# A change to a kernel

A Trainium2 kernel in Tile. Each change is traced through the code before it is run; then its result is given, and at the end why.

## The inputs

From the reference program:

~~~python
D_MODEL = 1024
BATCH = 1
SEQ = 256
DEPTH = 2
F32 = jnp.float32
CTX_LEN = 256
GRID_W = 64
HEAD_DIM = 64
GROUP_WIDTH = D_MODEL // 4
BLOCK = 128
NORM_EPS = 1e-6
ROPE_BASE = 10000.0
SWA_HEADS = GROUP_WIDTH // HEAD_DIM
SWA_KV_HEADS = SWA_HEADS // 2
WINDOW = 128
RET_HEADS = GROUP_WIDTH // HEAD_DIM
RET_CHUNK = 128
DIFF_HEADS = GROUP_WIDTH // HEAD_DIM
DIFF_DIM = HEAD_DIM // 2
LRU_WIDTH = GROUP_WIDTH
LRU_BLOCKS = 4
LRU_BLOCK = LRU_WIDTH // LRU_BLOCKS
CONV_WIDTH = 4
LRU_C = 8.0
D_FF = 2816
N_EXPERTS = 8
TOP_K = 2
D_FF_EXPERT = 3584
PROJ_WIDTHS = (
    SWA_HEADS * HEAD_DIM, SWA_KV_HEADS * HEAD_DIM, SWA_KV_HEADS * HEAD_DIM,
    RET_HEADS * HEAD_DIM, RET_HEADS * HEAD_DIM, RET_HEADS * HEAD_DIM, RET_HEADS * HEAD_DIM,
    DIFF_HEADS * 2 * DIFF_DIM, DIFF_HEADS * 2 * DIFF_DIM, DIFF_HEADS * HEAD_DIM,
    LRU_WIDTH, LRU_WIDTH)
D_IN = sum(PROJ_WIDTHS)
kernel_name = 'hybrid_parallel_heads_dit_block'
~~~

The reference program's inputs, by name, type and shape:

~~~text
x: float32 [1, 256, 1024]
c: float32 [1, 1024]
ctx: float32 [1, 256, 1024]
c_ctx: float32 [1024]
w_ada: float32 [2, 1024, 6144]
b_ada: float32 [2, 6144]
g_norm1: float32 [2, 1024]
g_norm2: float32 [2, 1024]
w_in: float32 [2, 1024, 2816]
w_out: float32 [2, 1024, 1024]
attn_sink: float32 [2, 4]
ret_decay_logit: float32 [2, 2, 4]
ret_gn: float32 [2, 256]
diff_lambda: float32 [2, 4, 32]
diff_gn: float32 [2, 256]
conv_w: float32 [2, 4, 256]
conv_b: float32 [2, 256]
lru_wa: float32 [2, 2, 4, 64, 64]
lru_ba: float32 [2, 2, 256]
lru_wx: float32 [2, 2, 4, 64, 64]
lru_bx: float32 [2, 2, 256]
lru_lambda: float32 [2, 2, 256]
ffn_w1: float32 [1, 1024, 2816]
ffn_w3: float32 [1, 1024, 2816]
ffn_w2: float32 [1, 2816, 1024]
moe_router: float32 [1, 1024, 8]
moe_w1: float32 [1, 8, 1024, 3584]
moe_w3: float32 [1, 8, 1024, 3584]
moe_w2: float32 [1, 8, 3584, 1024]
final_norm: float32 [1024]
~~~

## The kernel

This version passes the check below. Parts that the changes do not touch are left out, as marked.

~~~python
import math
from contextlib import ExitStack, nullcontext
import numpy as np
import concourse.bass as bass
import concourse.tile as tile
from concourse import mybir
F32 = mybir.dt.float32
F32R = mybir.dt.float32r
I32 = mybir.dt.int32
U32 = mybir.dt.uint32
AF = mybir.ActivationFunctionType
ALU = mybir.AluOpType
AX = mybir.AxisListType
PSUM = bass.MemoryType.PSUM
P = 128
D = 1024
KT = D // P
NL = 256
NT = 512
HD = 64
WINDOW = 128
EPS = 1e-6
FF = 2816
NF = FF // P
HF = NF // 2
NE = 8
FE = 3584
NCH = FE // 512
CAPS = ((128,), (128, 64), (128,), (128,), (64,), (64,), (64,), (64,))
SHORT = ((64,), (128, 64), (128,), (64,), (64,), (64,), (64,), (64,))
ORDER = ((0, 7), (4, 3), (1, 1), (4, 4), (1, 1), (5, 4), (1, 1), (5, 3), (2, 7), (6, 1), (1, 1), (6, 4), (1, 1),
         (6, 2), (3, 7), (7, 2), (1, 1), (7, 3), (1, 1), (7, 2))
ORDER_SHORT = ((0, 3), (1, 1), (0, 3), (2, 1), (0, 1), (3, 2), (1, 1), (3, 3), (2, 1), (3, 2), (4, 1), (1, 1), (4, 3),
               (2, 1), (4, 3), (1, 1), (5, 3), (2, 1), (5, 3), (1, 1), (5, 1), (6, 2), (2, 1), (6, 3), (1, 1), (6, 2),
               (7, 1), (2, 1), (7, 3), (1, 1), (7, 1), (2, 1), (7, 2))
OVER = tuple(sum(c) for c in CAPS)
def paired(caps):
    return caps == (64,)
NEG = -1e30
GELU_C = math.sqrt(2.0 / math.pi)
_LC = {}
# ... lines 42 to 50 left out
NCST = _off
_TA = {n: i * P for i, n in enumerate(("ident", "ones", "half", "r64", "r32"))}
NTA = P * len(_TA)
_TR = {n: i * P for i, n in enumerate(("iota", "iota64", "fold"))}
NTR = P * len(_TR)
NTS = P + 32
_TM = {"ma": 0, "mb": P, "cosA": 256, "sinA": 512, "cosR": 768, "sinR": 1024, "cosD": 1280, "sinD": 1536}
NTM = 1792
TICKS = (((0,) * 8, 0, 1, 1), ((0,) * 8, 0, 1, 2))
class Net:
    def __init__(self, ctx, tc, I, out):
# ... lines 62 to 64 left out
        self.const = ctx.enter_context(tc.tile_pool(name="const", bufs=1))
        self.cst = self.const.tile([P, NCST], F32, name="cst")
        self.tab = self.const.tile([P, NTA], F32, name="tab")
        self.X = self.const.tile([P, KT, NT], F32, name="X")
        self.mod = [self.const.tile([P, 48, 2], F32, name=f"mod{l}") for l in range(2)]
        self.amp = [[self.const.tile([P, KT, 2], F32, name=f"amp{l}{i}") for i in range(2)] for l in range(2)]
        self.sc = self.const.tile([P, KT, 32], F32, name="sc")
# ... lines 72 to 82 left out
    def acopy(self, o, i):
        self.nc.scalar.activation(o, i, AF.Copy)
    def nm(self, s):
        self.uid += 1
        return f"{s}_{self.uid}"
    def c(self, name, l=0, i=None, n=1):
        o, w = _LC[l, name]
        return self.cst[:, o:o + w] if i is None else self.cst[:, o + i:o + i + n]
    def t(self, name, n=P):
        if name in _TR:
            return self.tabr[:, _TR[name]:_TR[name] + n]
        return self.tab[:, _TA[name]:_TA[name] + n]
    def stile(self, tag, dt, base, i):
        n = self.nr[i]
        self.nr[i] += 1
        more = self.extra[1 + i] if self.extra else 0
        own = n % (base + more) >= base
        pool, bufs, t = (self.extra[0], more, tag + "x") if own else (self.stream, base, tag)
        return pool, dict(tag=t, bufs=bufs)
    def dq(self):
        self.ndq += 1
        return self.nc.scalar if self.ndq <= 8 and self.ndq % 2 else self.nc.sync
    def raw(self, src, n=2048):
        if self.ring:
            t = self.ring[self.nr[0] % len(self.ring)]
            self.nr[0] += 1
        else:
            pool, kw = self.stile("raw", F32, 3, 0)
            t = pool.tile([P, 2048], F32, name=self.nm("raw"), **kw)
        self.dq().dma_start(t[:, :n], src)
        return t
    def wtile(self, name):
        pool, kw = self.stile("w", F32R, 3, 1)
        return pool.tile([P, 2048], F32R, name=self.nm(name), **kw)
# ... lines 117 to 133 left out
    def weights(self, src, n=2048, step=1024):
        return self.split(self.raw(src, n), n, step)
    def to_parts(self, hi, lo, src):
        self.nc.scalar.activation(hi, src, AF.Copy)
        return self.nc.vector.tensor_sub(lo, src, hi.bitcast(F32))
    def mm3(self, out, lhi, llo, rhi, rlo, first, last):
        mm = self.nc.tensor.matmul
        mm(out, llo, rhi, start=first, stop=False)
        mm(out, lhi, rlo, start=False, stop=False)
        mm(out, lhi, rhi, start=False, stop=last)
    def silu_c(self):
        nc = self.nc
        nc.vector.memset(self.sc, 0.0)
        cc = self.c("c")
        th = self.const.tile([P, 16], F32, name="thc")
        nc.scalar.activation(th, cc, AF.Tanh, scale=0.5)
        nc.vector.scalar_tensor_tensor(th, th, 1.0, cc, ALU.add, ALU.mult)
        nc.vector.tensor_scalar(self.sc[:, :, 0:2], th.rearrange("p (k s) -> p k s", s=2), 0.5, None, ALU.mult)
    def scratch(self, pool, bufs):
        return lambda name: pool.tile([P, 512], F32, tag="t", name=self.nm(name), bufs=bufs)
    def ada(self, l, g, scratch):
        nc = self.nc
        st = {}
        def step(k):
            if k == 0:
                st["ps"] = self.ps.tile([P, 512], F32, tag="ada", name=self.nm("ada"), bufs=1)
            w = self.raw(self.I["ada"][l, g, k])
            for j in range(4):
                nc.tensor.matmul(st["ps"][32 * j:32 * j + 32, :], self.sc[:, k, :], w[:, j * 512:(j + 1) * 512],
                                 start=k == 0, stop=k == KT - 1)
        def last():
            sb = scratch()("adas")
            nc.scalar.activation(sb, st["ps"], AF.Copy)
            pt = self.ps.tile([P, 512], F32, tag="tp", name=self.nm("adat"))
# ... lines 168 to 181 left out
    def ada_first(self, b, scratch):
        nc = self.nc
        ps = self.ps.tile([P, 512], F32, tag="ada", name=self.nm("ada"), bufs=1)
# ... lines 185 to 191 left out
        pt = self.ps.tile([P, 512], F32, tag="tp", name=self.nm("adat"))
        for c in range(4):
            nc.tensor.transpose(pt[:, c * P:(c + 1) * P], sb[:, c * P:(c + 1) * P], self.t("ident"))
        r = self.const.tile([P, 4, 2], F32, tag="rs", name=self.nm("adar"), bufs=2)
# ... lines 196 to 203 left out
    def tick(self, n=1):
        for _ in range(n):
            if self.bg:
                self.bg.pop(0)()
    def mcol(self, l, i, k, s):
        return self.mod[l][:, i * 8 + k, s:s + 1]
    def squares(self, k, n, pool):
        nc = self.nc
        sq = pool("nsq" if k else "nacc")
        nc.scalar.activation(sq[:, :n], self.X[:, k, :n], AF.Square)
        if k:
            nc.vector.tensor_add(self.acc[:, :n], self.acc[:, :n], sq[:, :n])
        else:
            self.acc = sq
    def rstd(self, n, pool):
        return self.inv_rms(self.acc, n, 1.0 / D, 1, pool)
    def inv_rms(self, sq, n, scale, halves, pool):
# ... lines 221 to 224 left out
        pc = self.ps.tile([P, 512], F32, tag="tp", name=self.nm("nms"))
        for t in range(nt):
            nc.tensor.matmul(pc[:, t * halves:(t + 1) * halves], sq[:, t * P:(t + 1) * P], cols, start=True, stop=True)
        r = self.const.tile([P, 8], F32, tag="rs", name=self.nm("rs"), bufs=2)
        nc.scalar.activation(r[:, :nt * halves], pc[:, :nt * halves], AF.Sqrt, bias=self.c("eps"), scale=scale)
        nc.vector.reciprocal(r[:, :nt * halves], r[:, :nt * halves])
        pr = self.ps.tile([P, 512], F32, tag="tp", name=self.nm("nrb"))
# ... lines 232 to 240 left out
        return pr
    def modulate(self, l, i, n, hhi, hlo, r, k, tmp):
        nc = self.nc
        y = tmp()
        for s in range(n // NL):
            c = slice(s * NL, (s + 1) * NL)
            a, b = self.amp[l][i][:, k, s:s + 1], self.mcol(l, 3 * i, k, s)
            nc.vector.scalar_tensor_tensor(y[:, c], self.X[:, k, c], a, r[:, c], ALU.mult, ALU.mult)
            nc.scalar.activation(hhi[:, k, c], y[:, c], AF.Identity, bias=b)
            nc.vector.scalar_tensor_tensor(hlo[:, k, c], y[:, c], b, hhi[:, k, c].bitcast(F32), ALU.add, ALU.subtract)
    def mixers(self, l, r=None):
# ... lines 252 to 254 left out
        with ExitStack() as cx:
            mp = cx.enter_context(tc.tile_pool(name=f"mix{l}", bufs=1))
            hhi = self.hp.tile([P, KT, NT], F32R, tag="hhi", name=f"hhi{l}")
            hlo = self.hp.tile([P, KT, NT], F32R, tag="hlo", name=f"hlo{l}")
            self.tm = mp.tile([P, NTM], F32, name=f"tm{l}")
            bd = mp.tile([P, 8, P], F32, name=f"bd{l}")
            self.mp = mp
            mk = {"o": lambda: mp.tile([P, KT, NT], F32, tag="o", name=self.nm("o")),
                  "V": lambda: mp.tile([P, 4, 640], F32, tag="V", name=self.nm("V"))}
# ... lines 264 to 301 left out
            def proj(w, i, n):
                hi, lo = w[i]
                ps = self.ps.tile([P, 512], F32, tag="mm", name=self.nm("pp"))
                for k in range(KT):
                    s = slice(k * P, (k + 1) * P)
                    self.mm3(ps[:, :n], hi[:, s], lo[:, s], hhi[:, k, :n], hlo[:, k, :n], k == 0, k == KT - 1)
                return ps
            def pair(j, n):
                w = self.weights(I["win"][l, j])
                self.tick(TICKS[l][0][j])
                return [proj(w, i, n) for i in range(2)]
# ... lines 313 to 328 left out
            ohi = self.hp.tile([P, KT, NT], F32R, tag="hhi", name=f"ohi{l}")
            olo = self.hp.tile([P, KT, NT], F32R, tag="hlo", name=f"olo{l}")
            for k in range(KT):
                self.to_parts(ohi[:, k, :nq], olo[:, k, :nq], o[:, k, :nq])
            for j in range(4):
                w = self.weights(I["wout"][l, j])
                for i in range(2):
                    m = 2 * j + i
                    hi, lo = w[i]
                    ps = self.ps.tile([P, 512], F32, tag="mm", name=self.nm("po"))
# ... lines 339 to 347 left out
    def vproj(self, l, ch, hhi, hlo):
        nc = self.nc
        mm = nc.tensor.matmul
        pv = [self.ps.tile([P, 512], F32, tag=t, name=self.nm("pv")) for t in ("mm", "mm", "sc", "sc")]
        for k0 in range(0, KT, 2):
            if k0 % 4 == 0:
                w = self.weights(self.I["winv"][l, ch, k0 // 4], 1280, 640)
            V = yield
# ... lines 356 to 363 left out
        for tt in range(4):
            nc.scalar.activation(V[:, tt, ch * 320:(ch + 1) * 320], pv[tt][:, :320], AF.Copy)
        yield
    def residual(self, l, i, m, ps, n):
        for s in range(n // NL):
            sl = slice(s * NL, (s + 1) * NL)
            self.nc.vector.scalar_tensor_tensor(self.X[:, m, sl], ps[:, sl], self.mcol(l, i, m, s),
                                                self.X[:, m, sl], ALU.mult, ALU.add)
    SLOTS = dict(qk=10, a=8, p=5, pt=3, n=3, hn=2)
    def T(self, name, tag="a"):
        return self.mp.tile([P, 520], F32, tag=tag, name=self.nm(name), bufs=self.SLOTS[tag])[:, :512]
    def S(self, name, n=1, bufs=4):
        return self.mp.tile([P, n], F32, tag=f"s{n}", name=self.nm(name), bufs=bufs)
    def softplus_neg(self, out, z, n):
        nc = self.nc
        w = self.mp.tile([P, 5, n], F32, tag="spn", name=self.nm("spn"), bufs=2)
# ... lines 380 to 394 left out
    def small(self, l):
        nc, mp = self.nc, self.mp
        r = {}
        sp2 = mp.tile([P, 2, 4], F32, name=f"sp2{l}")
# ... lines 399 to 402 left out
        hb = mp.tile([P, 8], F32, name=f"hb{l}")
# ... lines 404 to 406 left out
        lg = mp.tile([P, 4, 8], F32, name=f"lg{l}")
# ... lines 408 to 412 left out
        lam = mp.tile([P, 4], F32, name=f"lam{l}")
        dl2 = mp.tile([P, 2, 32], F32, name=f"dl2{l}")
# ... lines 415 to 422 left out
        gn = mp.tile([P, 4], F32, name=f"gn{l}")
# ... lines 424 to 427 left out
    def decay(self, h, lg, dist):
        nc = self.nc
        dpos, dneg, dl = dist
        W = []
# ... lines 432 to 444 left out
    def tmv(self, name):
        return self.tm[:, _TM[name]:_TM[name] + NL]
    def rope(self, ps, n, scale, kind, rot):
        nc = self.nc
        q = self.T("rp", "qk")
        nc.scalar.activation(q[:, :n], ps[:, :n], AF.Copy, scale=scale)
        pr = self.ps.tile([P, 512], F32, tag="tp", name=self.nm("rot"))
        nc.tensor.matmul(pr[:, :NL], self.t(rot), q[:, :NL], start=True, stop=True)
        m = self.T("rm", "n")
        nc.vector.tensor_mul(m[:, :NL], pr[:, :NL], self.tmv("sin" + kind))
        nc.vector.tensor_mul(q[:, :NL], q[:, :NL], self.tmv("cos" + kind))
        nc.vector.tensor_add(q[:, :NL], q[:, :NL], m[:, :NL])
        return q
    def silu_in(self, ps, n):
        nc = self.nc
        g = self.T("sg", "qk")
        nc.scalar.activation(g[:, :n], ps[:, :n], AF.Tanh, scale=0.5)
        nc.vector.scalar_tensor_tensor(g[:, :n], g[:, :n], 1.0, ps[:, :n], ALU.add, ALU.mult)
        return g
    def gelu_in(self, ps, n):
        nc = self.nc
        y, z = self.T("gy"), self.T("gz", "n")
        nc.scalar.activation(y[:, :n], ps[:, :n], AF.Copy)
        nc.scalar.activation(z[:, :n], ps[:, :n], AF.Square)
        nc.vector.tensor_scalar(z[:, :n], z[:, :n], 0.044715, 1.0, ALU.mult, ALU.add)
        nc.vector.tensor_mul(z[:, :n], z[:, :n], y[:, :n])
        nc.scalar.activation(z[:, :n], z[:, :n], AF.Tanh, scale=GELU_C)
        nc.vector.scalar_tensor_tensor(y[:, :n], z[:, :n], 1.0, y[:, :n], ALU.add, ALU.mult)
        return y
    def lru_in(self, l, j, ps):
        nc = self.nc
        xp = self.mp.tile([P, 520], F32, tag="a", name=self.nm("xp"), bufs=self.SLOTS["a"])
# ... lines 477 to 487 left out
    def lru(self, l, j, u, gl, bd, cols, o, full):
# ... lines 489 to 491 left out
        for d in range(2):
            th = []
            for g in range(2):
                ps = self.ps.tile([P, 512], F32, tag="sc", name=self.nm("gate"))
# ... lines 496 to 523 left out
    def head_rstd(self, y, n):
        nc = self.nc
        sq = self.T("hq", "hn")
        nc.scalar.activation(sq[:, :n], y[:, :n], AF.Square)
        return self.inv_rms(sq, n, 1.0 / HD, 2, lambda name: self.T(name, "n"))
    def transpose_p(self, ps, nk):
        nc = self.nc
        out = []
        for i0 in range(0, nk, 2):
            pt = self.ps.tile([P, 512], F32, tag="tp", name=self.nm("ptp"))
# ... lines 534 to 541 left out
    def blocks(self, full):
        return [(0, 0, 4), (P, 0, 4)] + ([(2 * P, NL, 2), (3 * P, NL, 2)] if full else [])
    def pv(self, po, q0, k0, nk, pts, V, vcols):
        for i in range(nk):
            for hd, vcol in enumerate(vcols):
                c = (2 * (i % 2) + hd) * P
                self.nc.tensor.matmul(po[hd * HD:(hd + 1) * HD, q0:q0 + P], V[:, k0 // P + i, vcol:vcol + HD],
                                      pts[i // 2][:, c:c + P], start=i == 0, stop=i == nk - 1)
    def diff(self, l, q, k, V, cols, o, full):
        nc = self.nc
        n = NT if full else NL
        for j in range(2):
            po = self.ps.tile([P, 512], F32, tag="acc", name=self.nm("do"), bufs=1)
            for q0, k0, nk in self.blocks(full):
                w = nk * P
                pw = []
                for h in (2 * j, 2 * j + 1):
                    pm = []
                    mx = self.S("mx", 8, 6)
                    for m in range(2):
                        r = (h % 2) * HD + 32 * m
                        ps = self.ps.tile([P, 512], F32, tag="sc", name=self.nm("ds"))
# ... lines 564 to 583 left out
    def swa(self, l, q, k, V, cols, o, full):
# ... lines 585 to 587 left out
        for j in range(2):
            po = self.ps.tile([P, 512], F32, tag="acc", name=self.nm("ao"), bufs=1)
            r = j * HD
            for bi, (q0, k0, nk) in enumerate(self.blocks(full)):
                w = nk * P
                pw = []
                for h in (2 * j, 2 * j + 1):
                    ps = self.ps.tile([P, 512], F32, tag="sc", name=self.nm("as"))
# ... lines 596 to 614 left out
    def retention(self, l, q, k, g, V, cols, o, full):
# ... lines 616 to 622 left out
        for j in range(2):
            po = self.ps.tile([P, 512], F32, tag="acc", name=self.nm("ro"), bufs=1)
            for h in (2 * j, 2 * j + 1):
                r = (h % 2) * HD
                W = self.decay(h, cols["lg"], dist)
                self.tick(TICKS[l][2])
                for qs, keys in [(0, ((0, 0), (1, 0), (2, 1), (3, 1)))] + ([(NL, ((2, 0), (3, 0)))] if full else []):
                    for i, (kt, tb) in enumerate(keys):
                        if i % 2 == 0:
                            ps = self.ps.tile([P, 512], F32, tag="sc", name=self.nm("rs"))
# ... lines 633 to 646 left out
    def ffn(self, l):
        nc, I = self.nc, self.I
        with self.tc.tile_pool(name="ffn", bufs=1) as fp:
            hhi = self.hp.tile([P, KT, NT], F32R, tag="hhi", name="fhhi")
            hlo = self.hp.tile([P, KT, NT], F32R, tag="hlo", name="fhlo")
# ... lines 652 to 660 left out
            for hf in range(2):
                uhi = fp.tile([P, HF, NT], F32R, tag="uhi", name=f"uhi{hf}")
                ulo = fp.tile([P, HF, NT], F32R, tag="ulo", name=f"ulo{hf}")
                f = 0
                while f < HF:
                    nf = 2 if f == 0 else 1
                    w = [self.weights(I["ffn13"][hf * HF + f + i]) for i in range(nf)]
                    pss = [[self.ps.tile([P, 512], F32, tag=t, name=self.nm("pf")) for t in ("mm", "sc")] for _ in range(nf)]
# ... lines 669 to 675 left out
                    for i in range(nf):
                        u = fp.tile([P, NT], F32, tag="u", name=self.nm("u"), bufs=2)
# ... lines 678 to 682 left out
                for m in range(KT):
                    w = self.weights(I["ffn2"][hf, m], HF * P)
                    ps = self.ps.tile([P, 512], F32, tag=("mm", "sc")[m % 2], name=self.nm("pf2"))
# ... lines 686 to 694 left out
    def route_start(self, l):
        nc, rp = self.nc, self.rp
        st = self.rt = {}
        mk = st["mk"] = lambda name, shape, dt=F32: rp.tile(shape, dt, name=name)
# ... lines 699 to 703 left out
        def step(half):
# ... lines 705 to 708 left out
            pt = self.ps.tile([P, 512], F32, tag="ada", name=self.nm("sht"), bufs=1)
# ... lines 710 to 714 left out
            pb = self.ps.tile([P, 512], F32, tag="ada", name=self.nm("shr"), bufs=1)
# ... lines 716 to 723 left out
    def route_step(self, l, m):
        nc, st = self.nc, self.rt
        x = self.X[:, m, :NL]
        if m == 0:
            st["lg"] = [self.ps.tile([P, 512], F32, tag="tp", name=self.nm("lgt")) for _ in range(2)]
            st["zt"] = [self.ps.tile([P, 512], F32, tag=t, name=self.nm("zt"), bufs=n)
# ... lines 730 to 739 left out
        for tt in range(2):
# ... lines 741 to 743 left out
    def route(self, l):
        nc, st = self.nc, self.rt
        mk = st["mk"]
        tab = st["tab"]
        upper, io8 = tab[:, :P], tab[:, P:P + 8]
        ps = self.ps.tile([P, 512], F32, tag="mm", name=self.nm("rss"))
        for tt in range(2):
            nc.tensor.matmul(ps[:, tt:tt + 1], st["acc"][:, tt * P:(tt + 1) * P], self.t("ones", 1), start=True, stop=True)
        rs = st["rs"] = mk("rrs", [P, 2])
        nc.scalar.activation(rs, ps[:, :2], AF.Sqrt, bias=self.c("eps"), scale=1.0 / D)
        nc.vector.reciprocal(rs, rs)
        M = mk("M", [P, 2, NE])
        gate = mk("gate", [P, 2, NE])
        T2 = range(2)
        lg, mx, fx, w, oh = ([mk(f"{n}{tt}", sh) for tt in T2] for n, sh in (
            ("lgt", [P, NE]), ("mx", [P, 8]), ("fx", [P, 8]), ("w", [P, 4]), ("oh", [P, 2, NE])))
        ix = [mk(f"ix{tt}", [P, 8], U32) for tt in T2]
        for tt in T2:
            nc.vector.scalar_tensor_tensor(lg[tt], st["lg"][tt][:, :NE], rs[:, tt:tt + 1], st["bias"], ALU.mult, ALU.add)
            nc.vector.max(mx[tt], lg[tt])
            nc.vector.max_index(ix[tt], mx[tt], lg[tt])
            nc.vector.tensor_copy(fx[tt], ix[tt])
            nc.vector.tensor_scalar(oh[tt][:, 1], io8, fx[tt][:, 1:2], None, ALU.is_equal)
            nc.vector.scalar_tensor_tensor(M[:, tt], io8, fx[tt][:, 0:1], oh[tt][:, 1], ALU.is_equal, ALU.add)
        ps = self.ps.tile([P, 512], F32, tag="mm", name="cnt")
        MM = M.rearrange("p t e -> p (t e)")
        nc.tensor.matmul(ps[:, 0:16], upper, MM, start=True, stop=True)
        nc.tensor.matmul(ps[:, 16:32], self.t("ones"), MM, start=True, stop=True)
        pm = mk("pm", [P, 2, NE])
        nc.vector.tensor_scalar(pm, M, -4096.0, 4096.0, ALU.mult, ALU.add)
        self.rows(0, M[:, :, 0])
        nc.vector.tensor_add(pm, pm, ps[:, 0:16].rearrange("p (t e) -> p t e", t=2))
        nc.vector.tensor_add(pm[:, 1], pm[:, 1], ps[:, 16:24])
        tot = mk("tot", [P, 2, NE])
        nc.vector.tensor_copy(tot.rearrange("p t e -> p (t e)"), ps[:, 16:32])
        st["top"], st["fx"] = (mx, oh, w), fx
        st["lists"] = tot, pm, gate
        self.spos, self.sgate = ([[v[:, tt, 0:1]] for tt in T2] for v in (pm, gate))
    def rows(self, half, after):
        nc, st = self.nc, self.rt
        late = st["mk"](f"late{half}", [P, 2])
        nc.vector.scalar_tensor_tensor(late, after, 0.0, st["rs"], ALU.mult, ALU.add)
        for tt in range(2):
            xs = self.X[:, 4 * half:4 * half + 4, NL + tt * P:NL + (tt + 1) * P]
            zt = st["zt"][2 * tt + half].rearrange("p (k c) -> p k c", k=4)
            ins = nc.vector.scalar_tensor_tensor(xs, zt, late[:, tt:tt + 1], xs, ALU.mult, ALU.add)
        return ins
    def gates(self):
        nc, st = self.nc, self.rt
        T2 = range(2)
        mx, oh, w = st["top"]
        gate = st["lists"][2]
        for tt in T2:
            nc.vector.tensor_sub(w[tt][:, 0:1], mx[tt][:, 1:2], mx[tt][:, 0:1])
            nc.scalar.activation(w[tt][:, 1:2], w[tt][:, 0:1], AF.Exp)
            nc.vector.tensor_scalar(w[tt][:, 2:3], w[tt][:, 1:2], 1.0, None, ALU.add)
            nc.vector.reciprocal(w[tt][:, 2:3], w[tt][:, 2:3])
            nc.vector.tensor_mul(w[tt][:, 3:4], w[tt][:, 1:2], w[tt][:, 2:3])
            nc.vector.tensor_scalar(oh[tt][:, 0], st["tab"][:, P:P + 8], st["fx"][tt][:, 0:1], w[tt][:, 2:3],
                                    ALU.is_equal, ALU.mult)
            nc.vector.scalar_tensor_tensor(gate[:, tt], oh[tt][:, 1], w[tt][:, 3:4], oh[tt][:, 0], ALU.mult, ALU.add)
    def rank(self):
        nc, st = self.nc, self.rt
        mk, tab = st["mk"], st["tab"]
        io8, low = tab[:, P:P + 8], tab[:, P + 8:P + 16]
        over, short = tab[:, P + 16:P + 24], tab[:, P + 24:P + 32]
        tot, pm, gate = st["lists"]
        key, cmp, rank = mk("key", [P, NE]), mk("cmp", [P, NE, NE]), mk("rank", [P, NE])
        nc.vector.tensor_scalar(key, low, 1e-3, None, ALU.mult)
        ln = mk("len", [P, NE])
        nc.vector.tensor_add(ln, tot[:, 0], tot[:, 1])
        nc.vector.tensor_add(key, key, ln)
        kf = key.unsqueeze(1).to_broadcast([P, NE, NE])
        ke = key.unsqueeze(2).to_broadcast([P, NE, NE])
        nc.vector.tensor_tensor(cmp, kf, ke, ALU.is_gt)
        nc.vector.reduce_sum(rank, cmp, AX.X)
        perm = mk("perm", [P, NE, NE])
        nc.vector.tensor_tensor(perm, rank.unsqueeze(1).to_broadcast([P, NE, NE]),
                                io8.unsqueeze(2).to_broadcast([P, NE, NE]), ALU.is_equal)
        def by_slot(name, v):
            tmp = mk(name + "_t", [P, NE, NE])
            nc.vector.tensor_mul(tmp, perm, v.unsqueeze(1).to_broadcast([P, NE, NE]))
            r = mk(name, [P, NE])
            nc.vector.reduce_sum(r, tmp, AX.X)
            return r
        order = by_slot("order", io8)
        count = by_slot("count", ln)
        self.oi, self.ci = mk("oi", [P, NE], I32), mk("ci", [P, NE + 2], I32)
        nc.vector.tensor_copy(self.oi, order)
        more = mk("more", [P, NE + 2])
        for c, v in ((NE + 1, short), (NE, over)):
            nc.vector.tensor_sub(more[:, :NE], count, v)
            nc.vector.tensor_scalar(more[:, :NE], more[:, :NE], 0.0, None, ALU.max)
            nc.vector.reduce_sum(more[:, c:c + 1], more[:, :NE], AX.X)
        nc.vector.tensor_copy(self.ci, more)
        self.rows(1, self.rt["lists"][1][:, :, 0])
        self.gates()
        for n, v, at in (("sp", pm, self.spos), ("sg", gate, self.sgate)):
            for tt in range(2):
                r = by_slot(f"{n}{tt}", v[:, tt])
                at[tt] += [r[:, q:q + 1] for q in range(1, NE)]
    def places(self, s, base, width):
        nc, mo = self.nc, self.mo
        G = mo.tile([P, 2, P], F32, tag="G", name=self.nm("G"), bufs=2)
        sp = mo.tile([P, 4], F32, tag="spb" if s == 1 else "sp", name=self.nm("spb"),
                     bufs=2 if s == 1 else 3)
        for tt in range(2):
            at = self.spos[tt][s]
            if base:
                nc.vector.tensor_scalar(sp[:, tt:tt + 1], at, float(-base), None, ALU.add)
                at = sp[:, tt:tt + 1]
            nc.vector.tensor_scalar(G[:, tt], self.t("iota" if width == P else "iota64"), at, None, ALU.is_equal)
        return G, sp
    def gather(self, s, base, width, first=False, whole=False):
        nc, mo, aux = self.nc, self.mo, self.aux
        big = "b" if s == 1 else ""
        G, sp = self.places(s, base, width)
        GT = mo.tile([P, NL], F32R, tag="GT" + big, name=self.nm("GT"), bufs=2 if big else 3)
        if whole:
            xs = [mo.tile([P, KT, 64], F32, tag="xn", name=self.nm("xn"), bufs=2)]
        else:
            xs = [mo.tile([P, KT, P], F32R, tag=f"x{i}{big}{width if big else ''}", name=self.nm("xg"),
                          bufs=1 if big else 2) for i in range(2 if width == P else 1)]
        nk = 512 // width
        for part in range(KT // nk):
            pool, tag = (self.hpp, "h") if part and first else (aux, "x")
            px = pool.tile([P, 512], F32, tag=tag, name=self.nm("px"))
            for k in range(nk):
                kk = part * nk + k
                for tt in range(2):
                    nc.tensor.matmul(px[:, k * width:(k + 1) * width], self.X[:, kk, NL + tt * P:NL + (tt + 1) * P],
                                     G[:, tt, :width], start=tt == 0, stop=tt == 1)
            v = px.rearrange("p (k c) -> p k c", k=nk)
            sl = slice(part * nk, (part + 1) * nk)
            if whole:
                self.acopy(xs[0][:, sl], v)
            elif width == P:
                self.to_parts(xs[0][:, sl], xs[1][:, sl], v)
            else:
                self.to_parts(xs[0][:, sl, :64], xs[0][:, sl, 64:], v)
        pt = aux.tile([P, 512], F32, tag="x", name=self.nm("gt"))
        for tt in range(2):
            nc.tensor.transpose(pt[:, tt * P:(tt + 1) * P], G[:, tt], self.t("ident"))
        for tt in range(2):
            nc.tensor.matmul(pt[:, NL:NL + 1], G[:, tt], self.sgate[tt][s], start=tt == 0, stop=tt == 1)
        self.acopy(GT, pt[:, :NL])
        nc.vector.tensor_copy(sp[:, 2:3], pt[:, NL:NL + 1])
        return xs, GT, sp[:, 2:3]
    def combine(self, l, n, y, GT, gc, last=False):
        nc, mo = self.nc, self.mo
        yh = mo.tile([P, 512], F32R, tag="yh", name=self.nm("yh"), bufs=2)
        yl = mo.tile([P, 512], F32R, tag="yl", name=self.nm("yl"), bufs=2)
        nc.scalar.activation(yh, y, AF.Copy, scale=gc)
        nc.vector.scalar_tensor_tensor(yl, y, gc, yh.bitcast(F32), ALU.mult, ALU.subtract)
        for m2 in range(2):
            pool, tag = (self.hpp, "h") if last else (self.aux, "x")
            pc = pool.tile([P, 512], F32, tag=tag, name=self.nm("pc"))
            for i in range(2):
                m = 2 * m2 + i
                ms = slice(m * P, (m + 1) * P)
                nc.tensor.matmul(pc[:, i * NL:(i + 1) * NL], yl[:, ms], GT, start=True, stop=False)
                nc.tensor.matmul(pc[:, i * NL:(i + 1) * NL], yh[:, ms], GT, start=False, stop=True)
            for i in range(2):
                self.residual(l, 5, 4 * n + 2 * m2 + i, pc[:, i * NL:(i + 1) * NL], NL)
    def combine_pair(self, l, y, GT, gc, last=False):
        nc, mo = self.nc, self.mo
        yh = mo.tile([P, 512], F32R, tag="yh", name=self.nm("yh"), bufs=2)
        yl = mo.tile([P, 512], F32R, tag="yl", name=self.nm("yl"), bufs=2)
        nc.scalar.activation(yh, y, AF.Copy, scale=gc)
        nc.vector.scalar_tensor_tensor(yl, y, gc, yh.bitcast(F32), ALU.mult, ALU.subtract)
        for n in range(2):
            r = slice(n * 64, (n + 1) * 64)
            for m2 in range(2):
                pool, tag = (self.hpp, "h") if last else (self.aux, "x")
                pc = pool.tile([P, 512], F32, tag=tag, name=self.nm("pc"))
# ... lines 919 to 925 left out
    def part(self, expert, j, i):
        if isinstance(expert, int) and (j, i) in self.pre:
            return self.pre.pop((j, i))
        return self.raw(self.I["moe"][expert, j, i])
    def up_pair(self, expert, j, kh, x, ps):
        mm = self.nc.tensor.matmul
        ws = [self.part(expert, j, 2 * wi + kh) for wi in range(2)]
        for kk in range(4):
            for wi in range(2):
                mm(ps[64 * wi:64 * wi + 64], x[:, 4 * kh + kk], ws[wi][:, kk * 512:(kk + 1) * 512],
                   start=kh + kk == 0, stop=kh == 1 and kk == 3)
    def hidden_pair(self, a):
        nc, mo = self.nc, self.mo
        pt = self.hpp.tile([P, 512], F32, tag="h", name=self.nm("ht"))
        for i in range(4):
            nc.tensor.transpose(pt[:, i * P:(i + 1) * P], a[:, i * P:(i + 1) * P], self.t("ident"))
        v = pt.rearrange("p (f w c) -> p f w c", f=4, w=2)
        h = mo.tile([P, 4, 64], F32, tag="hn", name=self.nm("hn"), bufs=2)
        nc.scalar.activation(h, v[:, :, 0], AF.Silu)
        nc.vector.tensor_mul(h, h, v[:, :, 1])
        return h
    def down_pair(self, expert, j, h, y):
        mm = self.nc.tensor.matmul
        ws = [self.part(expert, j, 4 + n) for n in range(2)]
        for f in range(4):
            for n in range(2):
                mm(y[64 * n:64 * n + 64], h[:, f], ws[n][:, f * 512:(f + 1) * 512],
                   start=j == 0 and f == 0, stop=j == NCH - 1 and f == 3)
    def up(self, expert, j, wi, kh, blocks, pss):
        mm = self.nc.tensor.matmul
        if kh == 0:
            pss += [self.hpp.tile([P, 512], F32, tag="h", name=self.nm("ph")) for _ in blocks]
        ws = self.split(self.part(expert, j, 2 * wi + kh))
        for ps, (xs, *_) in zip(pss, blocks):
            todo = [(x, i, kk) for x in range(len(xs)) for i in range(2) for kk in range(4) if x + i < 2]
            todo.sort(key=lambda t: (t[2], t[0], -t[1]))
            for x, i, kk in todo:
                mm(ps, xs[x][:, 4 * kh + kk], ws[kk // 2][i][:, kk % 2 * 512:(kk % 2 + 1) * 512],
                   start=kh == 0 and (x, i, kk) == todo[0], stop=kh == 1 and (x, i, kk) == todo[-1])
    def hidden(self, acts):
        nc, mo = self.nc, self.mo
        parts = []
        for a in acts:
            pt = self.hpp.tile([P, 512], F32, tag="h", name=self.nm("ht"))
            hh = mo.tile([P, 4, P], F32R, tag="hh", name=self.nm("hh"), bufs=2)
            if len(a) == 1:
                for i in range(4):
                    nc.tensor.transpose(pt[:, i * P:(i + 1) * P], a[0][:, i * P:(i + 1) * P], self.t("ident"))
                hl = mo.tile([P, 4, P], F32R, tag="hl", name=self.nm("hl"), bufs=2)
                self.to_parts(hh, hl, pt.rearrange("p (f c) -> p f c", f=4))
                parts.append((hh, hl))
            else:
# ... lines 978 to 981 left out
                m = mo.tile([P, 256], F32, tag="nm", name=self.nm("nm"), bufs=1)
# ... lines 983 to 986 left out
        return parts
    def down(self, expert, j, n, parts, y, first, last):
        mm = self.nc.tensor.matmul
        ws = self.split(self.part(expert, j, 4 + n))
        for b, hs in enumerate(parts):
            yn = y(b)
            todo = [(x, i, f) for x in range(len(hs)) for i in range(2) for f in range(4) if x + i < 2]
            todo.sort(key=lambda t: (t[2], t[0], -t[1]))
            for x, i, f in todo:
                mm(yn, hs[x][:, f], ws[f // 2][i][:, f % 2 * 512:(f % 2 + 1) * 512],
                   start=first and (x, i, f) == todo[0], stop=last and (x, i, f) == todo[-1])
    def ytile(self):
        return self.yp.tile([P, 512], F32, tag="y", name=self.nm("y"))
    def slots(self, l, steps, order, caps, base=0, first=False):
        nc, mo = self.nc, self.mo
        state, todo = {}, None
        def start(s):
            if s not in state:
                state[s] = dict(blocks=[self.gather(s, base + b * P, w, first and not state, paired(caps[s]))
                                        for b, w in enumerate(caps[s])])
        def hidden(todo):
            s, j, acts = todo
            return s, j, self.hidden_pair(acts) if paired(caps[s]) else self.hidden(acts)
        def finish(todo, n):
            s, j, parts = todo
            st = state[s]
            if paired(caps[s]):
                if n:
                    return
                if j == 0:
                    st["y"] = self.ytile()
                self.down_pair(order[s], j, parts, st["y"])
                if j == NCH - 1:
                    self.combine_pair(l, st["y"], *st["blocks"][0][1:], last=s == steps[-1][0])
                return
            if len(st["blocks"]) == 1:
                if j == n == 0:
                    st["y"] = [self.ytile() for _ in range(2)]
                self.down(order[s], j, n, parts, lambda b: st["y"][n], j == 0, j == NCH - 1)
                if j == NCH - 1:
                    self.combine(l, n, st["y"][n], *st["blocks"][0][1:], last=s == steps[-1][0])
                return
            ys = []
            def temp(b):
                ys.append(self.ytile())
                return ys[b]
            if j == n == 0:
                st["acc"] = [mo.tile([P, D], F32, tag="yacc", name=self.nm("yacc"), bufs=2) for _ in parts]
            self.down(order[s], j, n, parts, temp, True, True)
            for acc, y, b in zip(st["acc"], ys, st["blocks"]):
                c = acc[:, n * 512:(n + 1) * 512]
                if j == 0:
                    nc.vector.tensor_copy(c, y)
                else:
                    nc.vector.tensor_add(c, c, y)
                if j == NCH - 1:
                    self.combine(l, n, c, *b[1:])
        for i, (s, j) in enumerate(steps):
# ... lines 1045 to 1050 left out
            if paired(caps[s]):
                ps = self.hpp.tile([P, 512], F32, tag="h", name=self.nm("ph"))
# ... lines 1053 to 1057 left out
                a = mo.tile([P, 512], F32, tag="act", name=self.nm("act"), bufs=4)
# ... lines 1059 to 1070 left out
            for ps, b in zip(pss, blocks):
                a = mo.tile([P, 512], F32, tag="act", name=self.nm("act"), bufs=4)
# ... lines 1073 to 1079 left out
            for a, ps, b in zip(acts, pss, blocks):
                if len(b[0]) > 1:
                    nc.vector.tensor_mul(a[0], a[0], ps)
                else:
                    a.append(mo.tile([P, 512], F32, tag="act", name=self.nm("act"), bufs=4))
# ... lines 1085 to 1095 left out
    def experts(self, cx, l, ps):
        nc, tc = self.nc, self.tc
        pool = lambda name, bufs, **kw: cx.enter_context(tc.tile_pool(name=name, bufs=bufs, **kw))
        mo = self.mo = pool("moe", 1, reuse_waits="tile")
        self.extra = (mo, 6, 1)
        mk = lambda tag, bufs, shape, dt: mo.tile(shape, dt, tag=tag, name=self.nm("first"), bufs=bufs)
        mk("G", 2, [P, 2, P], F32)
        mk("GT", 3, [P, NL], F32R)
        mk("sp", 3, [P, 4], F32)
        self.ring = [mo.tile([P, 2048], F32, name=self.nm("raw")) for _ in range(6)]
        self.ring += [self.stream.tile([P, 2048], F32, tag="raw", name=self.nm("raw"), bufs=3) for _ in range(3)]
# ... lines 1107 to 1112 left out
        self.tabr = mo.tile([P, NTR], F32, name="tabr2")
        mk("wx", 1, [P, 2048], F32R)
        nc.sync.dma_start(self.tabr, self.I["tabr"])
        self.rank()
# ... lines 1117 to 1120 left out
        order = {0: 0}
        for s in range(1, NE):
            order[s] = nc.values_load(self.oi[0:1, s:s + 1], engines=[mybir.EngineType.SP], min_val=0, max_val=NE - 1)
        def all_slots(caps, chunks):
            steps = []
            nxt = [0] * NE
            for e, n in chunks:
                steps += [(e, nxt[e] + i) for i in range(n)]
                nxt[e] += n
            assert nxt == [NCH] * NE
            self.pre = dict(pre)
            self.slots(l, steps, order, caps, first=True)
            self.finish()
        long = nc.values_load(self.ci[0:1, NE + 1:NE + 2], min_val=0, max_val=2 * NL)
        with tc.If(long > 0) as c:
            all_slots(CAPS, ORDER)
        with c.Else():
            all_slots(SHORT, ORDER_SHORT)
        more = nc.values_load(self.ci[0:1, NE:NE + 1], min_val=0, max_val=2 * NL)
        with tc.If(more > 0):
            for s in range(NE):
                n = nc.values_load(self.ci[0:1, s:s + 1], min_val=0, max_val=NL)
                with tc.If(n > 0):
                    self.slots(l, [(s, j) for j in range(NCH)], order, ((P,),) * NE, OVER[s])
            self.finish()
    def finish(self):
        nc, mo = self.nc, self.mo
        mk = lambda name: mo.tile([P, 2, NL], F32, tag="act", name=self.nm(name), bufs=4)
        pc = self.ytile()
        for k in range(0, KT, 2):
            sq = mk("fq")
            nc.scalar.activation(sq, self.X[:, k:k + 2, :NL], AF.Square)
            if k == 0:
                d = self.const.tile([P, 8], F32, tag="rs", name=self.nm("rs"), bufs=2)
                nc.scalar.activation(d[:, :1], sq[:, 0, :1], AF.Sqrt)
            for i in range(2):
                nc.tensor.matmul(pc[:, :NL], self.t("ones"), sq[:, i], start=k + i == 0, stop=k + i == KT - 1)
        r = mk("fr")[:, 0]
        nc.scalar.activation(r, pc[:, :NL], AF.Sqrt, bias=self.c("eps"), scale=1.0 / D)
        nc.vector.reciprocal(r, r)
        for k in range(0, KT, 2):
            o = mk("fo")
            for i in range(2):
                nc.vector.scalar_tensor_tensor(o[:, i], self.X[:, k + i, :NL], self.c("final", 0, k + i), r,
                                               ALU.mult, ALU.mult)
            nc.sync.dma_start(self.out[:, k:k + 2], o)
def backbone(ctx, tc, I, out, stop=None, dump=None):
    net = Net(ctx, tc, I, out)
    net.rp = ctx.enter_context(tc.tile_pool(name="route", bufs=1))
    net.stream = ctx.enter_context(tc.tile_pool(name="stream", bufs=2))
    p = ExitStack()
    net.ps = p.enter_context(tc.tile_pool(name="psg", bufs=2, space=PSUM))
    with tc.tile_pool(name="hp", bufs=1) as net.hp:
# ... lines 1174 to 1192 left out
def _feat(v, n):
    return np.ascontiguousarray(np.asarray(v).reshape(n, P).T)
def _constants():
    f = np.float32
    i = np.arange(P)
    tab = np.zeros((P, NTA), f)
    tr = np.zeros((P, NTR), f)
    ts = np.zeros((P, NTS), f)
    tab[:, _TA["ident"]:][:, :P] = np.eye(P)
    tab[:, _TA["ones"]:][:, :P] = 1.0
    tab[:, _TA["half"]:][:, :2] = (i[:, None] // HD) == np.arange(2)[None, :]
    ts[:, :P] = i[:, None] < i[None, :]
    tr[:, _TR["iota"]:][:, :P] = i[None, :]
    for name, d in (("r64", 64), ("r32", 32)):
        r = np.zeros((P, P), f)
        for o in range(P):
            if o % d < d // 2:
                r[o + d // 2, o] = -1.0
            else:
                r[o - d // 2, o] = 1.0
        tab[:, _TA[name]:][:, :P] = r
    tr[:, _TR["iota64"]:][:, :P] = i[None, :] % 64
    tr[:, _TR["fold"]:][:, :64] = i[:, None] % 64 == np.arange(64)[None, :]
    ts[:, P:P + 8] = np.arange(8)
    ts[:, P + 8:P + 16] = [1e7, 700, 600, 500, 400, 300, 200, 100]
    ts[:, P + 16:P + 24] = OVER
    ts[:, P + 24:] = [sum(b) if b != a else 1024 for a, b in zip(CAPS, SHORT)]
    tm = np.zeros((P, NTM), f)
    tm[:, _TM["ma"]:][:, :P] = np.where(i[None, :] <= i[:, None], 0.0, NEG)
    tm[:, _TM["mb"]:][:, :P] = np.where(i[None, :] >= i[:, None], 0.0, NEG)
    def put(name, ang, rep):
        tm[:, _TM["cos" + name]:][:, :NL] = np.tile(np.cos(ang).astype(f).T, (rep, 1))
        tm[:, _TM["sin" + name]:][:, :NL] = np.tile(np.sin(ang).astype(f).T, (rep, 1))
    def axial(dim):
        row = np.repeat(np.arange(NL // 64, dtype=f), 64)
        col = np.tile(np.arange(64, dtype=f), NL // 64)
        n = dim // 4
        inv = (f(10000.0) ** (-np.arange(n, dtype=f) / f(n))).astype(f)
        return np.concatenate([row[:, None] * inv, col[:, None] * inv], axis=-1)
# ... lines 1232 to 1237 left out
    dist = np.stack([np.maximum(dl, 0), np.maximum(-dl, 0), dl], axis=1).astype(f)
    return tab, tr, ts, tm, dist
def layout(inputs):
    a = {k: np.asarray(v) for k, v in inputs.items()}
# ... lines 1242 to 1246 left out
    def put(l, name, v):
        o, w = _LC[l, name]
        cst[:, o:o + w] = v
# ... lines 1250 to 1307 left out
def kernel(**inputs):
# ... lines 1309 to 1312 left out
    for name, v in layout(inputs).items():
        arrays[f"in_{name}"] = v
        I[name] = nc.dram_tensor(f"in_{name}", v.shape, mybir.dt.from_np(v.dtype), kind="ExternalInput").ap()
    out = nc.dram_tensor("out_0", (P, KT, NL), F32, kind="ExternalOutput").ap()
# ... lines 1317 to 1322 left out
~~~

## The check

Each version is built for the chip and then run in the instruction-level simulator with its race detector on. The run must end, and the outputs must be finite and agree with the reference within bounds. A version can fail by a data race, a semaphore race, a deadlock, NaN or inf, wrong values, a read of memory that it has not written, or a refusal by the build. The simulator fills memory that was never written with NaN and refuses most reads of bytes that still belong to an earlier tile. Tile gives a tile its slot at its first write; tiles of one tag take their slots in the order in which the code first writes them, while other ready work may be reordered; a deadlock over slots is found when the kernel is built.

## Change 1, to the kernel above

~~~diff
--- before.py
+++ after.py
@@ -769,16 +769,25 @@
         MM = M.rearrange("p t e -> p (t e)")
         nc.tensor.matmul(ps[:, 0:16], upper, MM, start=True, stop=True)
         nc.tensor.matmul(ps[:, 16:32], self.t("ones"), MM, start=True, stop=True)
+        tot = mk("tot", [P, 2, NE])
+        nc.vector.tensor_copy(tot.rearrange("p t e -> p (t e)"), ps[:, 16:32])
+        ln = mk("len", [P, NE])
+        nc.vector.tensor_add(ln, tot[:, 0], tot[:, 1])
+        long = mk("long", [P, NE + 1])
+        nc.vector.scalar_tensor_tensor(long[:, :NE], ln, 64.0, tab[:, P + 24:P + 32], ALU.is_gt, ALU.mult)
+        nc.vector.reduce_sum(long[:, NE:], long[:, :NE], AX.X)
+        self.long = mk("longi", [P, 1], I32)
+        nc.vector.tensor_copy(self.long, long[:, NE:])
         pm = mk("pm", [P, 2, NE])
         nc.vector.tensor_scalar(pm, M, -4096.0, 4096.0, ALU.mult, ALU.add)
         self.rows(0, M[:, :, 0])
         nc.vector.tensor_add(pm, pm, ps[:, 0:16].rearrange("p (t e) -> p t e", t=2))
         nc.vector.tensor_add(pm[:, 1], pm[:, 1], ps[:, 16:24])
-        tot = mk("tot", [P, 2, NE])
-        nc.vector.tensor_copy(tot.rearrange("p t e -> p (t e)"), ps[:, 16:32])
         st["top"], st["fx"] = (mx, oh, w), fx
-        st["lists"] = tot, pm, gate
-        self.spos, self.sgate = ([[v[:, tt, 0:1]] for tt in T2] for v in (pm, gate))
+        self.rows(1, pm[:, :, 0])
+        st["lists"] = ln, pm, gate
+        self.oi, self.ci = mk("oi", [P, NE], I32), mk("ci", [P, NE + 1], I32)
+        st["by"] = {n: mk(n, [P, NE]) for n in ("sp0", "sp1", "sg0", "sg1")}
     def rows(self, half, after):
         nc, st = self.nc, self.rt
         late = st["mk"](f"late{half}", [P, 2])
@@ -804,14 +813,12 @@
             nc.vector.scalar_tensor_tensor(gate[:, tt], oh[tt][:, 1], w[tt][:, 3:4], oh[tt][:, 0], ALU.mult, ALU.add)
     def rank(self):
         nc, st = self.nc, self.rt
-        mk, tab = st["mk"], st["tab"]
-        io8, low = tab[:, P:P + 8], tab[:, P + 8:P + 16]
-        over, short = tab[:, P + 16:P + 24], tab[:, P + 24:P + 32]
-        tot, pm, gate = st["lists"]
-        key, cmp, rank = mk("key", [P, NE]), mk("cmp", [P, NE, NE]), mk("rank", [P, NE])
+        mk, tab = lambda name, shape: self.mo.tile(shape, F32, tag=name, name=self.nm(name)), st["tab"]
+        io8, low, over = tab[:, P:P + 8], tab[:, P + 8:P + 16], tab[:, P + 16:P + 24]
+        ln, pm, gate = st["lists"]
+        key, rank = mk("key", [P, NE]), mk("rank", [P, NE])
+        cmp = mk("cmp", [P, NE, NE])
         nc.vector.tensor_scalar(key, low, 1e-3, None, ALU.mult)
-        ln = mk("len", [P, NE])
-        nc.vector.tensor_add(ln, tot[:, 0], tot[:, 1])
         nc.vector.tensor_add(key, key, ln)
         kf = key.unsqueeze(1).to_broadcast([P, NE, NE])
         ke = key.unsqueeze(2).to_broadcast([P, NE, NE])
@@ -821,27 +828,25 @@
         nc.vector.tensor_tensor(perm, rank.unsqueeze(1).to_broadcast([P, NE, NE]),
                                 io8.unsqueeze(2).to_broadcast([P, NE, NE]), ALU.is_equal)
         def by_slot(name, v):
-            tmp = mk(name + "_t", [P, NE, NE])
+            tmp = mk("cmp", [P, NE, NE])
             nc.vector.tensor_mul(tmp, perm, v.unsqueeze(1).to_broadcast([P, NE, NE]))
-            r = mk(name, [P, NE])
+            r = st["by"].get(name) or mk(name, [P, NE])
             nc.vector.reduce_sum(r, tmp, AX.X)
             return r
-        order = by_slot("order", io8)
-        count = by_slot("count", ln)
-        self.oi, self.ci = mk("oi", [P, NE], I32), mk("ci", [P, NE + 2], I32)
-        nc.vector.tensor_copy(self.oi, order)
-        more = mk("more", [P, NE + 2])
-        for c, v in ((NE + 1, short), (NE, over)):
-            nc.vector.tensor_sub(more[:, :NE], count, v)
-            nc.vector.tensor_scalar(more[:, :NE], more[:, :NE], 0.0, None, ALU.max)
-            nc.vector.reduce_sum(more[:, c:c + 1], more[:, :NE], AX.X)
-        nc.vector.tensor_copy(self.ci, more)
-        self.rows(1, self.rt["lists"][1][:, :, 0])
-        self.gates()
-        for n, v, at in (("sp", pm, self.spos), ("sg", gate, self.sgate)):
+        nc.vector.tensor_copy(self.oi, by_slot("order", io8))
+        for n, v, at in (("sp", pm, self.spos),):
             for tt in range(2):
                 r = by_slot(f"{n}{tt}", v[:, tt])
                 at[tt] += [r[:, q:q + 1] for q in range(1, NE)]
+        for n, v, at in (("sg", gate, self.sgate),):
+            for tt in range(2):
+                r = by_slot(f"{n}{tt}", v[:, tt])
+                at[tt] += [r[:, q:q + 1] for q in range(1, NE)]
+        more = mk("more", [P, NE + 1])
+        nc.vector.tensor_sub(more[:, :NE], by_slot("count", ln), over)
+        nc.vector.tensor_scalar(more[:, :NE], more[:, :NE], 0.0, None, ALU.max)
+        nc.vector.reduce_sum(more[:, NE:], more[:, :NE], AX.X)
+        nc.vector.tensor_copy(self.ci, more)
     def places(self, s, base, width):
         nc, mo = self.nc, self.mo
         G = mo.tile([P, 2, P], F32, tag="G", name=self.nm("G"), bufs=2)
@@ -881,6 +886,8 @@
                 self.to_parts(xs[0][:, sl], xs[1][:, sl], v)
             else:
                 self.to_parts(xs[0][:, sl, :64], xs[0][:, sl, 64:], v)
+        if first:
+            self.gates()
         pt = aux.tile([P, 512], F32, tag="x", name=self.nm("gt"))
         for tt in range(2):
             nc.tensor.transpose(pt[:, tt * P:(tt + 1) * P], G[:, tt], self.t("ident"))
@@ -1001,6 +1008,10 @@
         nc, mo = self.nc, self.mo
         state, todo = {}, None
         def start(s):
+            if len(self.spos[0]) == 1 and state:
+                self.rank()
+            if s not in order:
+                order[s] = nc.values_load(self.oi[0:1, s:s + 1], engines=[mybir.EngineType.SP], min_val=0, max_val=NE - 1)
             if s not in state:
                 state[s] = dict(blocks=[self.gather(s, base + b * P, w, first and not state, paired(caps[s]))
                                         for b, w in enumerate(caps[s])])
@@ -1113,14 +1124,10 @@
         self.tabr = mo.tile([P, NTR], F32, name="tabr2")
         mk("wx", 1, [P, 2048], F32R)
         nc.sync.dma_start(self.tabr, self.I["tabr"])
-        self.rank()
         ps.close()
         self.yp = pool("yp", 4, space=PSUM, reuse_waits="tile")
         self.hpp = pool("hpp", 3, space=PSUM, reuse_waits="tile")
         self.aux = pool("aux", 1, space=PSUM, reuse_waits="tile")
-        order = {0: 0}
-        for s in range(1, NE):
-            order[s] = nc.values_load(self.oi[0:1, s:s + 1], engines=[mybir.EngineType.SP], min_val=0, max_val=NE - 1)
         def all_slots(caps, chunks):
             steps = []
             nxt = [0] * NE
@@ -1129,10 +1136,12 @@
                 nxt[e] += n
             assert nxt == [NCH] * NE
             self.pre = dict(pre)
-            self.slots(l, steps, order, caps, first=True)
+            lists = self.rt["lists"]
+            self.spos, self.sgate = ([[v[:, tt, 0:1]] for tt in range(2)] for v in lists[1:])
+            self.slots(l, steps, {0: 0}, caps, first=True)
             self.finish()
-        long = nc.values_load(self.ci[0:1, NE + 1:NE + 2], min_val=0, max_val=2 * NL)
-        with tc.If(long > 0) as c:
+        long = nc.values_load(self.long[0:1, 0:1], min_val=0, max_val=NE + 2)
+        with tc.If(long > 2) as c:
             all_slots(CAPS, ORDER)
         with c.Else():
             all_slots(SHORT, ORDER_SHORT)
@@ -1141,7 +1150,7 @@
             for s in range(NE):
                 n = nc.values_load(self.ci[0:1, s:s + 1], min_val=0, max_val=NL)
                 with tc.If(n > 0):
-                    self.slots(l, [(s, j) for j in range(NCH)], order, ((P,),) * NE, OVER[s])
+                    self.slots(l, [(s, j) for j in range(NCH)], {0: 0}, ((P,),) * NE, OVER[s])
             self.finish()
     def finish(self):
         nc, mo = self.nc, self.mo
@@ -1216,7 +1225,7 @@
     ts[:, P:P + 8] = np.arange(8)
     ts[:, P + 8:P + 16] = [1e7, 700, 600, 500, 400, 300, 200, 100]
     ts[:, P + 16:P + 24] = OVER
-    ts[:, P + 24:] = [sum(b) if b != a else 1024 for a, b in zip(CAPS, SHORT)]
+    ts[:, P + 24:] = [3] + [1] * (NE - 1)
     tm = np.zeros((P, NTM), f)
     tm[:, _TM["ma"]:][:, :P] = np.where(i[None, :] <= i[:, None], 0.0, NEG)
     tm[:, _TM["mb"]:][:, :P] = np.where(i[None, :] >= i[:, None], 0.0, NEG)
~~~

### Trace

1. The diff in order.
 - `route`: `tot` and `len` move up. New tiles `long` [P,9] and `longi` [P,1] I32 appear. `rows(1, pm[:, :, 0])` moves in, and `oi`, `ci` [P,9] and `st["by"]` (four [P,8]) are created.
 - `rank`: scratch goes to `self.mo` with tags `key`, `rank`, `cmp`, `perm`, `order`, `count`, `more`. `by_slot` reuses tag `cmp`, and the overflow sum has one column.
 - `gather`: `if first: self.gates()`.
 - `slots.start`: calls `rank` and loads `order[s]` lazily.
 - `experts`: `rank` and the eager loads go, `spos`/`sgate` are rebuilt per branch, and the test becomes `long > 2`.
 - The overflow block gets a fresh `{0: 0}`.
 - `_constants`: columns P+24 onward become `[3] + [1] * 7`.

2. Is the branch condition equal to the old one? The old table compared CAPS with SHORT: slot 0 gives 64, slots 1 and 2 give 1024, slot 3 gives 64, the rest 1024. With 256 tokens, 1024 is never exceeded, so the old value is positive if slot 0 or slot 3 holds more than 64. Slot 0 is expert 0, since its key is 1e4 + len and so has rank 0. Slots 1 to 7 are the others in descending order, up to offsets of 0.1 to 0.7 that cannot reorder differing integer counts. Slot 3 exceeds 64 exactly when three of them do. The new sum is 3 for expert 0 plus 1 for each other expert above 64, so `long > 2` matches: two others give 2 (short) and three give 3 (long). The maximum is 3 + 7 = 10 = `NE + 2`, within `max_val`.

3. Are the operands of the new ops legal and written? `tab[:, P + 24:P + 32]` is 8 wide and NTS is 160, so it ends at the edge. The table's load is in left-out lines of `route_start`, but the old `rank` read the same columns as `short`. `long[:, :8]` is written by the `scalar_tensor_tensor`, then column 8 by the reduce, then `self.long` by the copy. All are VectorE on SBUF; `tot` reads `ps[:, 16:32]`, its one PSUM input, after both matmuls that fill 0:32. Each step depends on its predecessor through a tracked tile, so the semaphores that the Trainium skill asks for on a same-engine read after write come from those dependencies.

4. `rows(1, pm[:, :, 0])` in `route`: is `pm` final there? It follows both `tensor_add`s into `pm`. `late1 = pm * 0 + rs` is finite, since pm is at most a few thousand. `st["zt"][1]` and `[3]` are PSUM tiles of the old pool, and `ps.close()` still comes later. This move is in fact required: `rank` now runs after slot 0's gather. X chunks 4 to 7 at columns NL and up are therefore scaled before any gather reads them. Each instruction that scales X has one PSUM input, `zt`.

5. Who writes `gate` before its readers? The first slot has one block in CAPS `(128,)` and in SHORT `(64,)`, so `first and not state` holds once per branch. `gates()` is emitted before `nc.tensor.matmul(pt[:, NL:NL + 1], G[:, tt], self.sgate[tt][s])`, which reads `gate[:, tt, 0:1]`. The list `[v[:, tt, 0:1]]` is a view of the same tile, so the matmul waits on that write. Its inputs `mx`, `oh`, `w`, `fx` live in the route pool. The Else branch runs the same computation; `oh[:,0]` is rewritten and `oh[:,1]` is kept. That closes it for slot 0.

6. When does `rank` run? `start(0)`: `state` is empty, so there is no rank, and `order` already has 0. `start(4)`, the next slot in `ORDER` (in `ORDER_SHORT` it is slot 1): `len(self.spos[0]) == 1 and state` holds, so rank runs and extends both lists to 8. `start(7)`: the length is 8, so there is no second rank. Then Else: `self.spos, self.sgate` are rebuilt to length 1, so rank is traced there too. Without the rebuild Else would read `oi` that its path never wrote; the line in `all_slots` prevents that. In the overflow block `state` is empty and the length is 8, so the views are of `sp0`... in `st["by"]`, which whichever branch ran has written. `count`, `ci` and `oi` also get written in both.

7. Do register values cross a branch? `order` is a new `{0: 0}` in each `slots` call, including each nested overflow If, so every `values_load` of `oi` sits in the block that uses it. The main loop's call site of `start` is left out; the printed `finish` and `hidden` touch only slots whose `state` exists, hence started ones.

8. Tag `cmp` with one buffer: the comparison matrix is written, then read by `reduce_sum(rank, cmp, AX.X)`. After that `by_slot` writes a new `cmp`, reads it in its reduce, and the next call follows. Seven calls run (order, sp0, sp1, sg0, sg1, count: six, in fact), and none holds an old `cmp` past its reduce. `key`, `rank` and `perm` are each created once per rank. `rank` is last read by the perm comparison, and `order` by the copy to `oi`. No first write waits on a later reader, so there is no cycle.

9. Could SP wait for ever on `oi`? `values_load` on SP waits for VectorE's rank. VectorE's earlier work needs slot 0 weight DMAs, which are emitted before that load. `tabr` is fetched before the If. The rank itself needs no DMA issued after it, so the waits point backwards.

10. Values in `rank`: `more[:, :NE]` is count minus OVER, clamped, then summed into column 8; `ci` is wholly written, and the overflow load reads `NE:NE + 1`. The per-slot reads 0 to 7 match. `sg` by-slot reads `gate` after `gates()`, since `start(0)` precedes. `sp0`/`sg1` are rewritten in Else only on the path not taken by the If.

11. `st["by"].get(name) or mk(name, [P, NE])` depends on the truth value of a tile object. An ordinary object is true; if a tile were false, a fresh mo tile would be used under that name, returned and kept in the lists, which matters for the overflow block only. The printed lines do not define it.

12. Space: mo gains about 0.7 KiB, while the route pool loses eight [P,8,8] matrices of 256 bytes and more. The total falls.

13. Weighing: the riskiest new access is the overflow block and `more` reading `oi`, `ci` and `sp0`... that are first written inside a conditional. The line rebuilding `self.spos, self.sgate` in `all_slots` makes both branches write them. No fault was followed to a failure; the residue is the truth test of a tile and first writes inside an If. The forecast is a pass.

Verdict before the run: it passes the check (chance of passing: 82 in 100).

### Result

The version passed the check. It also gave the right result on a Trainium2 chip.

## Why change 1 passed

A near version read memory that it had not written, or went out of bounds:

~~~text
RuntimeError: Attempt to read data for sbuf tensor gate_7170 (id: 780) accessed memory that's uninitialized
~~~

From that version to this one:

~~~diff
--- before.py
+++ after.py
@@ -839,5 +839,4 @@
                 r = by_slot(f"{n}{tt}", v[:, tt])
                 at[tt] += [r[:, q:q + 1] for q in range(1, NE)]
-        self.gates()
         for n, v, at in (("sg", gate, self.sgate),):
             for tt in range(2):
@@ -888,4 +887,6 @@
             else:
                 self.to_parts(xs[0][:, sl, :64], xs[0][:, sl, 64:], v)
+        if first:
+            self.gates()
         pt = aux.tile([P, 512], F32, tag="x", name=self.nm("gt"))
         for tt in range(2):
~~~

The delicate place is slot 0. The change lets its gather run before `rank()`, because `start` calls `rank` only when `len(self.spos[0]) == 1 and state`, and `state` is empty for slot 0. That gather already reads `self.sgate[tt][s]` in the matmul into `pt[:, NL:NL + 1]`. With one entry per list, this is a view `v[:, tt, 0:1]` of `gate` itself, and only `gates()` writes `gate`.

The line that keeps it right is `if first: self.gates()`, traced before that matmul. `start` passes `first and not state`, and slot 0 has one block in both `CAPS` and `SHORT`, so each branch computes the gates once, before the read. The later `by_slot` for `sg0` and `sg1` then finds `gate` written too.

The near version had `self.gates()` inside `rank`, between the `sp` and `sg` loops. Slot 0's gather came first there, and the run stopped on `gate_7170` as uninitialized. The message names the tensor but not the reader. The other printed reader that runs before the overflow block, the `sg` loop, follows `gates()` in that version, which leaves that matmul. The deciding rule is the check's refusal of unwritten bytes, shown by the message; the order of write and read comes from the code.

The trace in hindsight. Step 5 decided it: it put `gates()` before the matmul that reads `gate`. Step 8 says "Seven calls run"; the count is six (`order`, `sp0`, `sp1`, `sg0`, `sg1`, `count`), as the same sentence corrects. Step 6 says that the overflow block's views are of `sp0` and the like; that holds for slots 1 to 7, while entry 0 of each list stays a view of `pm` or `gate`, which are written as well. Step 13 gave the riskiest access as `oi` and `sp0`, whereas the near version failed on `gate`, which step 5 had closed. Steps 7 and 9 lean on the left-out call site of `start`, and step 11 left a tile's truth value open. The pass and the chip result show the built kernel is sound on the tested inputs; they do not show which branch ran or whether the overflow block was entered. Step 2's equivalence, recounted, holds: 3 + 7 = 10 is `NE + 2`.

To carry over. When a ranking step is deferred until after the first slot's gather, list every tile that this gather reads and check that each one's writer is traced before it in every branch, not inside the deferred step.
